# A change to a kernel

A Trainium2 kernel in Tile. Each change is traced through the code before it is run; then its result is given, and at the end why.

## The inputs

From the reference program:

~~~python
D_MODEL = 1024
BATCH = 1
SEQ = 512
DEPTH = 1
MEM_LEN = 256
HEAD_DIM = 64
N_MIXERS = 4
MIX_W = 256
Q_BLOCK = 128
NSA_HEADS = 4
NSA_KV_HEADS = 2
NSA_GROUP = NSA_HEADS // NSA_KV_HEADS
CMP_LEN = 32
CMP_STRIDE = 16
CMP_HID = 256
SEL_BLOCK = 64
SEL_TOPK = 8
WINDOW = 512
FORCE_SCORE = 1e4
SB_HEADS = 4
RNN_W = 256
RNN_BLOCKS = 4
RNN_BW = RNN_W // RNN_BLOCKS
CONV_W = 4
LRU_C = 8.0
MLA_HEADS = 4
MLA_Q_RANK = 192
MLA_KV_RANK = 128
MLA_NOPE = 64
MLA_ROPE = 32
MLA_V = 64
ROPE_THETA = 10000.0
X_HEADS = 4
X_HEAD_DIM = 128
N_GROUPS = 4
EXPERTS_PER_GROUP = 8
N_EXPERTS = N_GROUPS * EXPERTS_PER_GROUP
TOPK_IN_GROUP = 2
D_EXPERT = 512
EXPERT_CHUNK = 256
DN_ALPHA = (2.0 * DEPTH) ** 0.25
DN_BETA = (8.0 * DEPTH) ** -0.25
LN_EPS = 1e-5
RMS_EPS = 1e-6
IN_OFFSETS = tuple(int(o) for o in np.concatenate([[0], np.cumsum(IN_SPLITS)[:-1]]))
N_IN = sum(IN_SPLITS)
kernel_name = 'hybrid_nsa_sb_rglru_mla_hmoe_deepnorm'
~~~

The reference program's inputs, by name, type and shape:

~~~text
x: float32 [1, 512, 1024]
mem: float32 [1, 256, 1024]
w_in: float32 [1, 1024, 6764]
nsa_cmp_pos: float32 [1, 2, 32, 64]
nsa_cmp_w1: float32 [1, 2, 2048, 256]
nsa_cmp_w2: float32 [1, 2, 256, 64]
rnn_conv_w: float32 [1, 4, 256]
rnn_conv_b: float32 [1, 256]
rnn_ga_w: float32 [1, 4, 64, 64]
rnn_ga_b: float32 [1, 256]
rnn_gx_w: float32 [1, 4, 64, 64]
rnn_gx_b: float32 [1, 256]
rnn_lambda: float32 [1, 256]
mla_q_norm: float32 [1, 192]
mla_kv_norm: float32 [1, 128]
mla_w_uq: float32 [1, 192, 384]
mla_w_ukv: float32 [1, 128, 512]
w_branch: float32 [1, 4, 256, 1024]
w_out: float32 [1, 1024, 1024]
ln1_g: float32 [1, 1024]
ln1_b: float32 [1, 1024]
x_wq: float32 [1, 1024, 512]
x_wkv: float32 [1, 1024, 1024]
x_wo: float32 [1, 512, 1024]
ln2_g: float32 [1, 1024]
ln2_b: float32 [1, 1024]
moe_rg_w: float32 [1, 1024, 4]
moe_rg_b: float32 [1, 4]
moe_re_w: float32 [1, 1024, 32]
moe_re_b: float32 [1, 32]
moe_w_gu: float32 [1, 32, 1024, 1024]
moe_w_down: float32 [1, 32, 512, 1024]
ln3_g: float32 [1, 1024]
ln3_b: float32 [1, 1024]
~~~

## The kernel

This version passes the check below. Parts that the changes do not touch are left out, as marked.

~~~python
from contextlib import ExitStack
import numpy as np
import concourse.bass as bass
import concourse.bacc as bacc
import concourse.tile as tile
from concourse import mybir
from concourse.ap import dram_disjoint_views
from concourse.bass_utils import run_bass_kernel_spmd
F32 = mybir.dt.float32
F32R = mybir.dt.float32r
BF16 = mybir.dt.bfloat16
F16 = mybir.dt.float16
I32 = mybir.dt.int32
U32 = mybir.dt.uint32
AF = mybir.ActivationFunctionType
ALU = mybir.AluOpType
AX = mybir.AxisListType
PSUM = bass.MemoryType.PSUM
S = 512
D = 1024
NT = 4
NK = 8
E = 32
ALPHA = 2.0 ** 0.25
NEG = -1.0e30
SLOT = 64
SPAN = (0, 1), (0, 1, 2), (1, 2, 3), (2, 3)
RW = 40
IN_BUFS = 23
S_BUFS = 8
SW = 520
BR_BUFS = 4
_W = (256, 128, 128, 128, 128, 128, 128, 12, 256, 256, 256, 256, 256, 192, 128, 32, 4096)
_O = np.concatenate([[0], np.cumsum(_W)[:-1]]).astype(int)
(O_AQ, O_AKC, O_AVC, O_AKS, O_AVS, O_AKW, O_AVW, O_AG, O_BQ, O_BK, O_BV, O_CX, O_CG, O_DCQ, O_DCKV,
 O_DKR, O_MG) = [int(o) for o in _O]
N_IN = int(sum(_W))
T_KC, T_VC, T_Q0, T_Q1, T_KS, T_KW, T_MIX, T_BQ0, T_BQ1, T_BK0, T_BK1, T_CKV, T_CQ, T_X0, T_X1, T_G0, T_G1 = range(17)
def _r(a, n):
    return np.arange(a, a + n)
_TILES = [
    _r(O_AKC, 128), _r(O_AVC, 128), _r(O_AQ, 128), _r(O_AQ + 128, 128), _r(O_AKS, 128), _r(O_AKW, 128),
    np.concatenate([_r(O_DCQ + 128, 64), _r(O_DKR, 32), _r(O_AG, 12), np.full(20, N_IN)]),
    _r(O_BQ, 128), _r(O_BQ + 128, 128), _r(O_BK, 128), _r(O_BK + 128, 128),
    _r(O_DCKV, 128), _r(O_DCQ, 128),
    _r(O_CX, 128), _r(O_CX + 128, 128), _r(O_CG, 128), _r(O_CG + 128, 128),
]
_C_IDENT = 0
_C_ALIBI = 128
_C_CAUSAL = _C_ALIBI + 512
_C_SB1 = _C_CAUSAL + 512
_C_SB0 = _C_SB1 + 128
_C_END = _C_SB0 + 128
_C_CMP = _C_END
_C_ROPE = _C_CMP + 512
_C_PERM = _C_ROPE + 512
_C_ALL = _C_PERM + 128
_M_IOTA = 0
_M_IDX = 0
_M_GRP = 256
_M_SLOT = _M_GRP + 32
_M_LIM = _M_SLOT + 16
_M_END = _M_LIM + 8
_M_TRI = _M_END
_M_ALL = _M_TRI + 128
_P_CONVW = 0
_P_CONVB = 8
_P_GAB = 10
_P_GXB = 12
_P_LAM = 14
_P_QN = 16
_P_KVN = 18
_P_POS = 19
_P_W2 = 51
_P_END = _P_W2 + 256
def _constants():
    f = np.float32
    c = np.zeros((128, _C_ALL), f)
    p = np.arange(128)[:, None]
    j = np.arange(512)[None, :] - 384
    c[:, _C_IDENT:_C_IDENT + 128] = np.eye(128, dtype=f)
    c[:, _C_ALIBI:_C_ALIBI + 512] = np.where(j <= p, -0.25 * (p - j) * 8.0, NEG * 8.0)
    c[:, _C_CAUSAL:_C_CAUSAL + 512] = np.where(j <= p, 0.0, NEG * 8.0)
    k = np.arange(128)[None, :]
    c[:, _C_SB1:_C_SB1 + 128] = (k >= p)
    c[:, _C_SB0:_C_SB0 + 128] = (k < p)
    cb = np.full((128, 4, 4, 32), NEG * 8.0)
    blk = np.arange(31) * 16 + 31
    for q in range(4):
        for h in range(4):
            dist = (128 * q + p) - blk[None, :]
            cb[:, q, h, :31] = np.where(dist >= 0, -0.25 * dist * 8.0, NEG * 8.0)
    c[:, _C_CMP:_C_CMP + 512] = cb.reshape(128, 512)
    inv = np.power(f(10000.0), -np.arange(0, 32, 2, dtype=f) / f(32))
    ang = np.arange(512, dtype=f)[:, None] * inv[None, :]
    co, si = np.cos(ang).T, np.sin(ang).T
    c[64:80, _C_ROPE:_C_ROPE + 512] = co
    c[80:96, _C_ROPE:_C_ROPE + 512] = co
    c[96:112, _C_ROPE:_C_ROPE + 512] = -si
    c[112:128, _C_ROPE:_C_ROPE + 512] = si
    for i in range(32):
        c[64 + (i + 16) % 32, _C_PERM + 96 + i] = 1.0
    m = np.zeros((128, _M_ALL), f)
    m[:, _M_IOTA:_M_IOTA + 256] = np.arange(256)[None, :]
    m[:, _M_TRI:_M_TRI + 128] = (p < k)
    m[:, _M_GRP:_M_GRP + 32] = np.arange(32)[None, :] // 8
    m[:, _M_SLOT:_M_SLOT + 16] = p + 128 * np.arange(16)[None, :]
    m[:, _M_LIM:_M_LIM + 4] = (1.0, 1.0, -1.0, -1.0)
    m[:, _M_LIM + 4:_M_LIM + 8] = (-1.5, -2.5, 0.5, 1.5)
    return c, m
def _ktiles(w, n):
    k, c = w.shape
    return np.ascontiguousarray(w.reshape(k // 128, 128, c // n, n).transpose(2, 1, 0, 3))
def _prep(inp):
    g = {n: np.asarray(v) for n, v in inp.items()}
    f = np.float32
    a = {}
    a["cst"], a["mcst"] = _constants()
    x = g["x"][0]
    a["x"] = np.ascontiguousarray(x)
    a["xT"] = np.ascontiguousarray(x.T).reshape(8, 128, 512)
    w = np.concatenate([g["w_in"][0], np.zeros((D, 1), f)], 1)
    a["winf"] = np.stack([_ktiles(w[:, t], 128)[0].reshape(128, 1024) for t in _TILES])
    wv = w[:, np.concatenate([_r(O_AVS, 128), _r(O_AVW, 128), _r(O_BV, 256)])]
    a["wv"] = np.ascontiguousarray(wv.reshape(4, 2, 128, 512).transpose(0, 2, 1, 3)).reshape(4, 128, 1024)
    a["wing"] = _ktiles(g["w_in"][0][:, O_MG:], 128).reshape(32, 128, 1024)
    wb = g["w_branch"][0].reshape(4, 2, 128, 2, 4, 128)
    a["wbr"] = np.ascontiguousarray(wb.transpose(0, 3, 2, 4, 1, 5)).reshape(8, 128, 1024)
    wo = g["w_out"][0].reshape(4, 2, 128, 2, 512)
    a["wout"] = np.ascontiguousarray(wo.transpose(3, 0, 2, 1, 4)).reshape(8, 128, 1024)
    a["wq"] = _ktiles(g["x_wq"][0], 128).reshape(4, 128, 1024)
    a["wk"] = _ktiles(g["x_wkv"][0][:, :512], 128).reshape(4, 128, 1024)
    v = g["x_wkv"][0][:, 512:].reshape(4, 2, 128, 512)
    a["wxv"] = np.ascontiguousarray(v.transpose(0, 2, 1, 3)).reshape(4, 128, 1024)
    mt = g["mem"][0].T.reshape(2, 4, 128, 256)
    a["memT"] = np.ascontiguousarray(mt.transpose(0, 2, 1, 3)).reshape(2, 128, 1024)
    a["wxo"] = np.ascontiguousarray(g["x_wo"][0]).reshape(4, 128, 1024)
    for n in ("ln1", "ln2", "ln3"):
        a[n] = np.stack([g[n + "_g"][0], g[n + "_b"][0]])
    rw = np.concatenate([g["moe_rg_w"][0], np.zeros((D, 4), f), g["moe_re_w"][0]], 1)
    a["rw"] = np.ascontiguousarray(rw.reshape(8, 128, RW).transpose(1, 0, 2)).reshape(128, 8 * RW)
    a["gbt"] = np.concatenate([g[n][0].reshape(8, 128) for n in ("ln2_g", "ln2_b", "ln3_g", "ln3_b")]).T.copy()
    a["rb"] = np.concatenate([g["moe_rg_b"][0], np.full(4, -3.0e38, f), g["moe_re_b"][0]])[None, :]
    gu = g["moe_w_gu"][0].reshape(E, 4, 2, 128, 1024)
    a["gu"] = np.ascontiguousarray(gu.transpose(0, 1, 3, 2, 4)).reshape(E, 4, 128, 2048)
    dn = g["moe_w_down"][0].reshape(E, 4, 128, 2, 2, 256)
    a["dn"] = np.ascontiguousarray(dn.transpose(0, 3, 2, 4, 1, 5)).reshape(E, 2, 128, 2048)
    a["w1"] = np.ascontiguousarray(g["nsa_cmp_w1"][0].reshape(2, 4, 4, 128, 256).transpose(1, 0, 3, 2, 4)).reshape(8, 128, 1024)
    p = np.zeros((128, _P_END), f)
    p[:, _P_CONVW:_P_CONVW + 8] = g["rnn_conv_w"][0].reshape(4, 2, 128).transpose(2, 1, 0).reshape(128, 8)
    for o, n in ((_P_CONVB, "rnn_conv_b"), (_P_GAB, "rnn_ga_b"), (_P_GXB, "rnn_gx_b"), (_P_LAM, "rnn_lambda")):
        p[:, o:o + 2] = g[n][0].reshape(2, 128).T
    qn = g["mla_q_norm"][0]
    p[:, _P_QN] = qn[:128]
    p[:64, _P_QN + 1] = qn[128:]
    p[:, _P_KVN] = g["mla_kv_norm"][0]
    p[:, _P_POS:_P_POS + 32] = g["nsa_cmp_pos"][0].reshape(2, 16, 128).transpose(2, 0, 1).reshape(128, 32)
    w = np.zeros((128, 2, 2, 128), f)
    for o, n in enumerate(("rnn_ga_w", "rnn_gx_w")):
        for i in range(4):
            t, s = divmod(i, 2)
            w[64 * s:64 * s + 64, o, t, 64 * s:64 * s + 64] = g[n][0][i]
    w2 = np.zeros((128, 3, 512), f)
    uq = g["mla_w_uq"][0].reshape(192, 4, 96)
    uq = np.concatenate([uq, uq[:, :, 80:96], uq[:, :, 64:80]], 2).reshape(192, 512)
    w2[:, 0] = uq[:128]
    w2[:64, 1] = uq[128:]
    ukv = g["mla_w_ukv"][0].reshape(128, 4, 128)
    w2[:, 2, :256] = ukv[:, :, :64].reshape(128, 256)
    w2[:, 2, 256:] = ukv[:, :, 64:].reshape(128, 256)
    a["wsm"] = np.stack([w2[:, :2].reshape(128, 1024),
                         np.concatenate([w2[:, 2], w.reshape(128, 512)], 1)])
    p[:, _P_W2:_P_W2 + 256] = g["nsa_cmp_w2"][0].reshape(2, 2, 128, 64).transpose(2, 0, 1, 3).reshape(128, 256)
    a["prm"] = p
    return a
def f32(ap):
    return ap.bitcast(F32)
class K:
    def __init__(self, tc, a, dbg=None):
        self.tc, self.nc, self.a, self.dbg = tc, tc.nc, a, dbg or {}
        self.n = 0
    def t(self, pool, shape, dt=F32, tag=None, bufs=None):
        self.n += 1
        kw = {} if bufs is None else {"bufs": bufs}
        return pool.tile(shape, dt, tag=tag, name=f"{tag}_{self.n}", **kw)
    def pool(self, st, name, bufs=1, **kw):
        return st.enter_context(self.tc.tile_pool(name=name, bufs=bufs, **kw))
    def dump(self, name, ap):
        if name in self.dbg:
            self.nc.sync.dma_start(self.dbg[name], ap)
    def raw(self, src, wp=None):
        t = self.t(wp or self.wp, [128, 1024], F32, "raw", 3)
        self.nc.sync.dma_start(t, src)
        return t
    def split(self, h, l, src):
        self.nc.scalar.activation(h, src, AF.Copy)
        self.nc.vector.tensor_tensor(l, src, f32(h), op=ALU.subtract)
    def wsplit(self, src, pool=False, r=None, wp=None):
        r = self.raw(src, wp) if r is None else r
        h = self.t(wp or self.wp, [128, 1024], F32R, "wh", 2 if wp is None else 3)
        l = self.t(wp or self.wp, [128, 1024], F32R, "wl", 2 if wp is None else 3)
        self.nc.scalar.activation(h, r, AF.Copy)
        (self.nc.gpsimd if pool else self.nc.vector).tensor_tensor(l, r, f32(h), op=ALU.subtract)
        return h, l
    def recip(self, t):
        for i in range(0, t.shape[1], 128):
            self.nc.vector.reciprocal(t[:, i:i + 128], t[:, i:i + 128])
    def mm(self, out, lhsT, rhs, start, stop):
        self.nc.tensor.matmul(out, lhsT, rhs, start=start, stop=stop, skip_group_check=True)
    def mm3(self, out, pairs, start=True, stop=True):
        n = len(pairs)
        for s in range(3):
            for i, (lh, ll, rh, rl) in enumerate(pairs):
                self.mm(out, ll if s == 2 else lh, rl if s == 1 else rh, start and s == 0 and i == 0,
                        stop and s == 2 and i == n - 1)
    def build(self):
        with ExitStack() as st:
            self.base = self.pool(st, "base")
            self.ident = self.t(self.base, [128, 128], F32, "ident")
            self.wp = self.pool(st, "wp")
            self.front()
            self.right = self.pool(st, "right", side="right")
            self.engines = {e.engine for e in (self.nc.tensor, self.nc.vector, self.nc.scalar)}
            with ExitStack() as order:
                self.mid(st, order)
                self.moe(st, order)
    def front(self):
        nc, a = self.nc, self.a
        with ExitStack() as st:
            cp = self.pool(st, "fconst")
            ip = self.pool(st, "fin")
            fp = self.pool(st, "fwork")
            ps = self.pool(st, "fps", space=PSUM)
# ... lines 234 to 277 left out
    def cc(self, o, n):
        return self.cst[:, o - 128:o - 128 + n]
    def pp(self, o, n=1):
        return self.prm[:, o:o + n]
# ... lines 282 to 286 left out
        def weight(i, half):
            r, h, l = [z[:, 512 * half:512 * half + 512] for z in w[i]]
            nc.sync.dma_start(r, a["winf"][(T_KC, T_VC)[i]][:, 512 * half:512 * half + 512])
            nc.scalar.activation(h, r, AF.Copy)
            (nc.gpsimd if i else nc.vector).tensor_tensor(l, r, f32(h), op=ALU.subtract)
        def column(k):
            r = self.t(self.ip, [128, 512], F32, "in", IN_BUFS)
            nc.sync.dma_start(r, a["xT"][k])
            self.split(self.XH[:, k, :], self.XL[:, k, :], r)
# ... lines 296 to 306 left out
    def first_proj(self, w):
        ps = [self.t(self.ps, [128, 512], F32, "mm", 3) for _ in range(2)]
        for i in range(2):
            for k in range(NK):
                _, h, l = [z[:, 128 * k:128 * k + 128] for z in w[i]]
                for s, (x, y) in enumerate(((h, self.XH), (h, self.XL), (l, self.XH))):
                    self.mm(ps[i], x, y[:, k, :], k == 0 and s == 0, k == NK - 1 and s == 2)
        return ps
    def proj(self, t, r=None):
        h, l = self.wsplit(self.a["winf"][t], r=r)
        ps = self.t(self.ps, [128, 512], F32, "mm", 3)
        self.mm3(ps, [(h[:, 128 * k:128 * k + 128], l[:, 128 * k:128 * k + 128], self.XH[:, k, :], self.XL[:, k, :])
                      for k in range(NK)])
        return ps
    def copy_out(self, ps, tag=None, bufs=None):
        t = self.t(self.ip, [128, 512], F32, tag, bufs) if tag else self.t(self.fp, [128, SW], F32, "S", S_BUFS)[:, :512]
        self.nc.scalar.activation(t, ps, AF.Copy)
        return t
    def stack_q(self, ps, scales=(1.0, 1.0)):
        nc = self.nc
        out = []
        for i in range(2):
            own, oth = slice(64 * i, 64 * i + 64), slice(64 - 64 * i, 128 - 64 * i)
            s = self.t(self.ip, [128, 512], F32R, "in", IN_BUFS)
            nc.scalar.activation(s[own], ps[own], AF.Copy, scale=scales[i])
            nc.vector.scalar_tensor_tensor(s[oth], ps[own], scales[i], f32(s[own]), op0=ALU.mult, op1=ALU.subtract)
            out.append(s)
        return out
# ... lines 335 to 347 left out
    def nsa_gates(self):
        nc = self.nc
        p = self.t(self.ps, [128, 512], F32, "t", 2)
        for q in range(NT):
            nc.tensor.transpose(p[:, 128 * q:128 * q + 128], self.tmix[:, 128 * q:128 * q + 128], self.ident)
        g = self.t(self.cp, [128, 4, 12], F32, "g12")
        nc.scalar.activation(g, p.rearrange("p (q c) -> p q c", c=128)[:, :, 96:108], AF.Tanh, scale=0.5)
        nc.vector.tensor_scalar(g, g, 0.5, 0.5, op0=ALU.mult, op1=ALU.add)
        self.g12 = g
# ... lines 357 to 369 left out
    def gelu2(self, x, n):
        nc = self.nc
        s = self.stile()[:, :n]
        nc.scalar.activation(s, x, AF.Square)
        nc.vector.tensor_scalar(s, s, 0.044715, 1.0, op0=ALU.mult, op1=ALU.add)
        nc.vector.tensor_tensor(s, s, x, op=ALU.mult)
        nc.scalar.activation(s, s, AF.Tanh, scale=float(np.sqrt(2.0 / np.pi)))
        nc.vector.scalar_tensor_tensor(s, s, 1.0, x, op0=ALU.add, op1=ALU.mult)
        return s
    def stile(self):
        return self.t(self.fp, [128, SW], F32, "S", S_BUFS)
# ... lines 381 to 404 left out
    def compress_hidden(self, c):
        ph = self.chid
        r = [[], []]
        for j in range(2):
            for i in range(2):
                t = self.t(self.ip, [128, 512], F32, "in", IN_BUFS)
                self.nc.sync.dma_start(t, self.a["w1"][2 * c + i][:, 512 * j:512 * j + 512])
                r[i].append(t)
        for j in range(4):
            for i in range(2):
                self.mm(ph[64 * i:64 * i + 64, 0:256], self.cw[i][c // 2][:, 4 * (c % 2) + j].rearrange("p g c -> p (g c)"),
                        r[i][j // 2][:, 256 * (j % 2):256 * (j % 2) + 256], c == 0 and j == 0, c == 3 and j == 3)
    def compress(self):
        nc, fp = self.nc, self.fp
# ... lines 419 to 495 left out
        tiles = []
# ... lines 497 to 513 left out
    def score64(self, qs, kh, kl):
        def f(q):
            n = max(256, 128 * (q + 1))
            ps = self.t(self.ps, [128, 512], F32, "s", 2)
            for i, k in enumerate((kh, kl)):
                self.mm(ps[:, :n], qs[:, 128 * q:128 * q + 128], k[:, :n], i == 0, i == 1)
            return ps
        return f
    def pv_pair(self, o, pairs, value, start, stop):
        for n, kt in enumerate((2, 3, 1, 0)):
            for i in (1, 0):
                self.mm(o[64 * i:64 * i + 64, 128 * kt:512], value(i, kt), pairs[i][kt][1], start and n == 0, stop and n == NT - 1)
    def branch(self, o):
        h = self.t(self.fp, [128, 512], F32R, "brh", BR_BUFS)
        l = self.t(self.fp, [128, 512], F32R, "brl", BR_BUFS)
        self.split(h, l, o)
        return h, l
# ... lines 531 to 543 left out
    def sb_proj(self):
        qs = self.stack_q(self.proj(T_BQ0)) + self.stack_q(self.proj(T_BQ1))
        ks = self.stack_k(self.proj(T_BK0)) + self.stack_k(self.proj(T_BK1))
        return qs, ks
# ... lines 548 to 669 left out
                def score(q, qh=qh, ql=ql, kh=khs[h], kl=kls[h]):
                    n = max(256, 128 * (q + 1))
                    sp = self.t(ps, [128, 512], F32, "s", 2)
                    tk = slice(128 * q, 128 * q + 128)
                    self.mm3(sp[:, :n], [(qh[0:96, tk], ql[0:96, tk], kh[0:96, :n], kl[0:96, :n])])
                    return sp
# ... lines 676 to 785 left out
    def mixed(self, mix):
        nc = self.nc
        self.XH = self.t(self.base, [128, 8, 512], F32R, "XH")
        self.XL = self.t(self.base, [128, 8, 512], F32R, "XL")
        for d in range(8):
            nc.scalar.activation(self.XH[:, d, :], mix[d], AF.Copy, scale=0.5)
            nc.vector.scalar_tensor_tensor(self.XL[:, d, :], mix[d], 0.5, f32(self.XH[:, d, :]), op0=ALU.mult, op1=ALU.subtract)
    def load_ln(self, pool, name, tag=None, bufs=None, queue=None):
        src = self.a[name]
        out = []
        for i in range(2):
            t = self.t(pool, [128, 1024], F32, tag[i] if tag else f"ln{i}", bufs)
            (queue or self.nc.gpsimd).dma_start(t, bass.AP(tensor=src.tensor, offset=src.offset + 1024 * i, ap=[[0, 128], [1, 1024]]))
            out.append(t)
        return out
    def residual(self, stat, q, ch, p, scale):
        z = self.xt[q][:, 512 * ch:512 * ch + 512]
        self.nc.vector.scalar_tensor_tensor(z, z, scale, p, op0=ALU.mult, op1=ALU.add, accum_out=stat[:, ch:ch + 1])
    def norm_whole(self, z, stat, scr):
        nc = self.nc
        c = lambda i: stat[:, i:i + 1]
        nc.vector.tensor_scalar(c(2), c(0), c(1), -1.0 / D, op0=ALU.add, op1=ALU.mult)
        nc.scalar.activation(scr, z, AF.Square, bias=c(2), accum_out=c(3))
        nc.vector.tensor_scalar(c(4), c(3), 1.0 / D, 1e-5, op0=ALU.mult, op1=ALU.add)
        nc.gpsimd.tensor_tensor(c(5), c(4), self.mhalf, op=ALU.pow)
    def norm_square(self, stat, q, ch, scr):
        c = lambda i: stat[:, i:i + 1]
        if ch == 0:
            self.nc.vector.tensor_scalar(c(8), c(0), -2.0 / D ** 1.5, None, op0=ALU.mult)
        cs = slice(512 * ch, 512 * ch + 512)
        self.nc.scalar.activation(scr, self.xt[q][:, cs], AF.Square, scale=D ** -0.5, bias=c(8), accum_out=c(3 + ch))
    def norm_stats(self, stat):
        nc = self.nc
        c = lambda i: stat[:, i:i + 1]
        nc.vector.tensor_tensor(c(9), c(1), c(0), op=ALU.subtract)
        nc.vector.tensor_scalar(c(2), c(0), c(1), -1.0 / D, op0=ALU.add, op1=ALU.mult)
        nc.vector.tensor_scalar(c(7), c(9), -1.0 / D ** 2, None, op0=ALU.mult)
        nc.vector.tensor_scalar(c(7), c(9), c(7), 1e-5, op0=ALU.mult, op1=ALU.add)
    def norm_rstd(self, stat):
        nc = self.nc
        c = lambda i: stat[:, i:i + 1]
        nc.vector.scalar_tensor_tensor(c(3), c(3), c(7), c(4), op0=ALU.add, op1=ALU.add)
        nc.gpsimd.tensor_tensor(c(5), c(3), self.mhalf, op=ALU.pow)
        nc.gpsimd.tensor_tensor(c(6), c(2), c(5), op=ALU.mult)
    def norm_apply(self, z, stat, gb):
        nc = self.nc
        c = lambda i: stat[:, i:i + 1]
        for h in range(2):
            cs = slice(512 * h, 512 * h + 512)
            nc.vector.scalar_tensor_tensor(z[:, cs], z[:, cs], c(2), gb[0][:, cs], op0=ALU.add, op1=ALU.mult)
            nc.vector.scalar_tensor_tensor(z[:, cs], z[:, cs], c(5), gb[1][:, cs], op0=ALU.mult, op1=ALU.add)
    def gains(self, ps, ch, src=None):
        src = self.gba if src is None else src
        out = []
        for i in range(2):
            p = self.t(ps, [128, 512], F32, "s", 2)
            for k in range(4):
                r = NK * i + 4 * ch + k
                self.mm(p[:, 128 * k:128 * k + 128], src[:, r:r + 1].to_broadcast([128, 128]), self.ident, True, True)
            out.append(p)
        return out
    def rejoin(self, qs):
        for q in qs:
            self.xt[q] = self.t(self.right, [128, 1024], F32, f"xt{q}", 1)
            self.nc.gpsimd.indirect_dma_start(out=self.xt[q], out_offset=None, in_=self.zd[:, :],
                                              in_offset=bass.IndirectOffsetOnAxis(ap=self.idx[:, q:q + 1], axis=0))
    def respread(self, qs):
        if qs[0] == 0:
            self.XH, self.XL = [[self.t(self.wp, [128, 1024], F32R, tag, 2) for _ in range(2)] for tag in ("wh", "wl")]
        elif qs[0] == 2:
            base = self.t(self.base, [128, 4, 1024], F32R, "XH")
            self.XH += [base[:, 0, :], base[:, 2, :]]
            self.XL += [base[:, 1, :], base[:, 3, :]]
        for q in qs:
            self.nc.scalar.activation(self.XH[q], self.xt[q], AF.Copy)
            self.nc.vector.tensor_tensor(self.XL[q], self.xt[q], f32(self.XH[q]), op=ALU.subtract)
    def regain(self, ch, gb, qs):
        for q in qs:
            z = self.xt[q][:, 512 * ch:512 * ch + 512]
            self.nc.vector.tensor_tensor(z, z, gb[0], op=ALU.mult)
            self.nc.vector.tensor_tensor(z, z, gb[1], op=ALU.add)
    def mid(self, outer, order):
# ... lines 868 to 880 left out
        with ExitStack() as st:
# ... lines 882 to 891 left out
            XH, XL = self.XH, self.XL
            with ExitStack() as sw:
                pre = self.pool(sw, "pre", side="right")
                def product(acc, w, kk, q):
                    tk, (h, l) = slice(128 * q, 128 * q + 128), w
                    self.mm3(acc, [(XH[:, 2 * kk + i, tk], XL[:, 2 * kk + i, tk], h[:, 512 * i:512 * i + 512],
                                    l[:, 512 * i:512 * i + 512]) for i in range(2)], start=kk == 0, stop=kk == 3)
                def chunk(j):
                    return self.wsplit(a["wout"][j], wp=pre if 3 <= j < 7 else None)
# ... lines 901 to 940 left out
            TH = self.t(self.base, [128, 8, 512], F32R, "XH")
            TL = self.t(self.base, [128, 8, 512], F32R, "XL")
# ... lines 943 to 970 left out
            def run(g):
                for _ in g:
                    pass
            qs = []
            def project(f):
                h, l = ws[f]
                p = self.t(ps, [128, 512], F32, "acc", 4)
                for s in range(3):
                    for k in range(NK):
                        self.mm(p, (l if s == 2 else h)[:, 128 * k:128 * k + 128], (TL if s == 1 else TH)[:, k, :],
                                s == 0 and k == 0, s == 2 and k == NK - 1)
                        if s == 1 and k == 3:
                            yield
                qh, ql = [self.t(mp, [128, 512], F32R, t, 3) for t in ("qh", "ql")] if f else qhl
                self.split(qh, ql, p)
                qs.append((qh, ql))
            probs = {}
            raws = {}
            def score(f):
                products(f)
                soften(f)
# ... lines 992 to 1035 left out
            def attend(f):
                po = self.t(ps, [128, 512], F32, "acc", 4)
                for m in range(2):
                    self.mm(po, vm[:, m, 128 * f:128 * f + 128], probs[f][m], m == 0, m == 1)
                self.split(oh[:, f, :], ol[:, f, :], po[:, :384])
                self.split(oh3[:, f, :], ol3[:, f, :], po[:, 384:])
            acc, wide = {}, []
            def widen(k, pool):
                if k < 2:
                    h = self.t(self.wp, [128, 1024], F32R, "wh", 2)
                    l = self.t(self.wp, [128, 1024], F32R, "wl", 2)
                else:
                    h, l = base[:, 2 * k - 4, :], base[:, 2 * k - 3, :]
                nc.scalar.activation(h, raw[k], AF.Copy)
                (nc.gpsimd if pool else nc.vector).tensor_tensor(l, raw[k], f32(h), op=ALU.subtract)
                wide.append((h, l))
            def out(q, ch, ks, tag="acc"):
                cs = slice(512 * ch, 512 * ch + 512)
                tk, oq = (slice(0, 128), (oh3, ol3)) if q == 3 else (slice(128 * q, 128 * q + 128), (oh, ol))
                if (q, ch) not in acc:
                    acc[q, ch] = self.t(ps, [128, 512], F32, tag, 4 if tag == "acc" else 2)
                for k in ks:
                    h, l = wide[k]
                    for s in range(3):
                        self.mm(acc[q, ch], oq[s == 2][:, k, tk], (l if s == 1 else h)[:, cs],
                                k == 0 and s == 0, k == 3 and s == 2)
            run(project(0))
            ws.append(self.wsplit(a["wq"][2]))
# ... lines 1064 to 1103 left out
            def rest(q, ch):
                self.residual(stat[q], q, ch, acc[q, ch], ALPHA)
                square(q, ch)
            def square(q, ch):
                self.norm_square(stat[q], q, ch, self.t(mq, [128, 1024], BF16, "sq")[:, :512])
                if ch == 1:
                    self.norm_stats(stat[q])
            def turn_z(q, ch):
                if ch == 0:
                    zT[q] = self.t(mq, [128, 8, 128], F32, "zT", 2)
                p = self.t(ps, [128, 512], F32, "t", 2)
                for k in range(4):
                    kk = 4 * ch + k
                    nc.tensor.transpose(p[:, 128 * k:128 * k + 128], self.xt[q][:, 128 * kk:128 * kk + 128], self.ident)
                nc.scalar.activation(zT[q][:, 4 * ch:4 * ch + 4, :], p.rearrange("p (k c) -> p k c", c=128), AF.Copy)
            def logits(q, ks=range(NK)):
                if q not in pls:
                    pls[q] = pls[q - 1][:, 256:512] if q % 2 else self.t(ps, [128, 512], F32, "s", 2)
                for k in ks:
                    self.mm(pls[q][:, :RW], zT[q][:, k, :], rw[:, k, :], k == 0, k == NK - 1)
            def spread(q):
                z = self.xt[q]
                nc.scalar.activation(z, z, AF.Identity, scale=stat[q][:, 5:6], bias=stat[q][:, 6:7])
                nc.scalar.dma_start(self.zd[128 * q:128 * q + 128, :], z)
                nc.scalar.activation(self.XH[q], z, AF.Copy)
            def lower(q):
                nc.vector.tensor_tensor(self.XL[q], self.xt[q], f32(self.XH[q]), op=ALU.subtract)
            def pick(q):
                return self.route(mq, q, pls[q][:, :RW], rb, stat[q])
            def choose(*g, n=99):
                while g and n:
                    g = [r for r in g if next(r, self) is None]
                    n -= 1
            hot = {}
            def mark(q):
                yield from self.place(mq, q, pls[q][:, 128:128 + E])
                hot[q] = yield from self.onehot_steps(q, self.sid[q], 256)
# ... lines 1141 to 1145 left out
            def layer(k):
                for t in late:
                    out(*t, [k])
# ... lines 1149 to 1228 left out
    def records(self, pool, tag):
        self.rec = self.t(pool, [128, NT, 8], F32, tag)
        self.eidx = [self.rec[:, q, 0:2] for q in range(NT)]
        self.rk = [self.rec[:, q, 2:4] for q in range(NT)]
        self.w = self.rec[:, :, 4:6]
# ... lines 1234 to 1254 left out
    def parts(self, src, t, r):
        nc = self.nc
        nc.vector.tensor_copy(t[:, 0], src)
        for i in (1, 2):
            nc.vector.tensor_tensor(r, r if i == 2 else src, t[:, i - 1], op=ALU.subtract)
            nc.vector.tensor_copy(t[:, i], r)
        return t
# ... lines 1262 to 1278 left out
    def sort_records(self, ps):
        p = self.t(ps, [128, 512], F32, "s", 2)
        for t in range(NT):
            for q in range(NT):
                self.mm(p[:, 24 * t:24 * t + 24].rearrange("p (i c) -> p i c", c=8), self.perm[q][:, 128 * t:128 * t + 128],
                        self.rec3[:, :, q], q == 0, q == NT - 1)
        return p
# ... lines 1286 to 1383 left out
    def count(self, mp, ps):
        nc = self.nc
        p = self.t(ps, [128, 512], F32, "s", 2)
        self.mm(p[:, 0:NT], self.tri[:, 128:129].to_broadcast([128, 128]), self.bad, True, True)
        more = self.t(mp, [128, 2], F32, "more")
        nc.vector.tensor_reduce(more[:, 0:1], p[:, 0:NT], axis=AX.X, op=ALU.max)
        nc.vector.tensor_scalar(more[:, 1:2], more[:, 0:1], 0.0, float(S), op0=ALU.is_gt, op1=ALU.mult)
        nc.vector.tensor_tensor(more[:, 0:1], self.most, more[:, 1:2], op=ALU.add)
        nc.vector.tensor_copy(self.cnt, more[:, 0:1])
# ... lines 1393 to 1409 left out
    def slot_rows(self, mp, p):
        nc = self.nc
        span = SPAN[p // 4]
        cs = slice(128 * span[0], 128 * span[-1] + 128)
        c = self.mc[:, _M_SLOT + p:_M_SLOT + p + 1]
        ohT = self.t(mp, [128, 512], F32R, "ohT", 2)
        ws = self.t(mp, [128, 3], F32, "ws", 3)
        nc.vector.tensor_scalar(ohT[:, cs], self.rows[0][:, cs], c, None, op0=ALU.is_equal)
        nc.vector.scalar_tensor_tensor(ohT[:, cs], self.rows[1][:, cs], c, f32(ohT[:, cs]), op0=ALU.is_equal, op1=ALU.add)
        for j in range(2):
            e = self.t(self.m0, [128, 512], F32, "wt", 2)
            nc.vector.scalar_tensor_tensor(e[:, cs], self.rows[j][:, cs], c, self.rows[2 + j][:, cs], op0=ALU.is_equal, op1=ALU.mult, accum_out=ws[:, j:j + 1])
        nc.vector.tensor_tensor(ws[:, 2:3], ws[:, 0:1], ws[:, 1:2], op=ALU.add)
        return ohT, ws[:, 2:3]
    def onehot_steps(self, q, rel, n):
        nc = self.nc
        oh = self.t(self.m0, [128, 256], F32R, f"oh{q}", 1)[:, :n]
        io = self.mc[:, _M_IOTA:_M_IOTA + n]
        t = self.t(self.m0, [128, 512], F32, "wt", 2)[:, :256][:, :n]
        nc.vector.tensor_scalar(t, io, rel[:, 0:1], None, op0=ALU.is_equal)
        yield
        nc.vector.scalar_tensor_tensor(oh, io, rel[:, 1:2], t, op0=ALU.is_equal, op1=ALU.add)
        return oh
    def onehots(self, rel, n, tiles=range(NT)):
        steps = [self.onehot_steps(q, rel[q], n) for q in tiles]
        out = []
        for i in range(0, len(steps), 2):
            for g in steps[i:i + 2]:
                next(g)
            out += [self.last(g) for g in steps[i:i + 2]]
        return dict(zip(tiles, out))
    def last(self, g):
        try:
            while True:
                next(g)
        except StopIteration as e:
            return e.value
    def weigh(self, rel, n):
        nc = self.nc
        io = self.mc[:, _M_IOTA:_M_IOTA + n]
        wo = [self.t(self.m0, [128, 256], F32, f"oh{q}", 1)[:, :n] for q in range(NT)]
        for q in range(NT):
            t = [self.t(self.m0, [128, 512], F32, "wt", 2)[:, :256][:, :n] for _ in range(2)]
            for j in range(2):
                nc.vector.tensor_scalar(t[j], io, rel[q][:, j:j + 1], self.w[:, q, j:j + 1], op0=ALU.is_equal, op1=ALU.mult)
            nc.vector.tensor_tensor(wo[q], t[0], t[1], op=ALU.add)
        return wo
    def collect(self, oh, q, bs, blocks=None, first=0, final=NT - 1, parts=(0, 1)):
        for b in bs:
            p = (blocks or self.blocks)[b]
            for i in range(2):
                d = 2 * b + i
                for j in parts:
                    xs = (self.XH, self.XL)[j]
                    self.mm(p[:, i, :oh.shape[1]], xs[q][:, 128 * d:128 * d + 128], oh, q == first and i == 0 and j == 0, q == final and j == 1)
    def deliver(self, p, b, dst):
        for k, t in enumerate(dst):
            w = t.shape[2]
            for d in (2 * b, 2 * b + 1):
                self.nc.scalar.activation(t[:, d, :], p[:, d - 2 * b, w * k:w * k + w], AF.Identity,
                                          scale=self.gbt[:, d:d + 1], bias=self.gbt[:, NK + d:NK + d + 1])
    def gather(self, ps, oh, dst, work=iter(())):
        for b in range(4):
            p = self.t(ps, [128, 2, 256], F32, "acc", 4)
            for q in oh:
                self.collect(oh[q], q, [b], {b: p}, min(oh), max(oh))
            self.deliver(p, b, dst)
            next(work, None)
            next(work, None)
    def slots(self, mp, ps, wo, cols):
        nc = self.nc
        n = cols.stop - cols.start
        pt = self.t(ps, [128, 512], F32, "s", 2)
        for q in range(NT):
            nc.tensor.transpose(pt[:n, 128 * q:128 * q + 128], wo[q][:, cols], self.ident)
        ohT = self.t(mp, [128, 512], F32R, "ohT", 2)
        ws = self.t(mp, [128, 1], F32, "ws", 3)
        nc.scalar.activation(ohT[:n], pt[:n], AF.Copy, accum_out=ws[:n])
        nc.vector.tensor_scalar(ohT[:n], pt[:n], 0.0, None, op0=ALU.not_equal)
        return ohT, ws
    def combine(self, ps, rows, ohT, yh, yl, tiles=range(NT), wide=False, sums={}):
        for i in range(2 * len(tiles)):
            ch, q = i // len(tiles), tiles[i % len(tiles)]
            cs = slice(512 * ch, 512 * ch + 512)
            p = self.t(ps, [128, 512], F32, "acc", 4) if wide == 2 or wide and i % 4 > 1 else self.t(ps, [128, 512], F32, "s", 2)
            self.mm(p, ohT[:rows, 128 * q:128 * q + 128], yh[:rows, cs], True, False)
            self.mm(p, ohT[:rows, 128 * q:128 * q + 128], yl[:rows, cs], False, True)
            z = self.xt[q][:, cs]
            kw = {"accum_out": sums[q][:, ch:ch + 1]} if q in sums else {}
            self.nc.vector.scalar_tensor_tensor(z, z, 1.0, p, op0=ALU.mult, op1=ALU.add, **kw)
            yield
    def halves(self, mp):
        t = self.t(mp, [128, 1024], F32, "hh", 1)
        return t[:, :512], t[:, 512:]
    def load(self, u, slot):
        src, (lo, hi, whole) = self.src[u], slot
        self.got[u], self.slot[u] = (lo, hi), slot
        if whole is not None and u not in self.apart:
            self.nc.sync.dma_start(whole, src)
        else:
# ... lines 1510 to 1517 left out
    def pair(self, t):
        return t[:, 0:1024], t[:, 1024:2048], t
    def load_first(self):
# ... lines 1521 to 1525 left out
        self.got, self.slot, self.eaten, self.later = {}, {}, set(), []
        n = len(self.src)
        self.apart = {n - 2, n - 1}
        self.in_ring = [j for j in range(n) if j not in self.once and j not in self.again.values()]
        for j in self.in_ring[:len(self.homes)]:
            self.load(j, self.homes[self.ci]())
# ... lines 1532 to 1534 left out
    def eat(self, *us):
        self.eaten.update(us)
        size = len(self.homes)
        while self.ci < len(self.in_ring) and self.in_ring[self.ci - size] in self.eaten:
            self.load(self.in_ring[self.ci], self.homes[self.ci % size]())
            self.ci += 1
        for u in us:
            if u in self.again:
                self.load(self.again[u], self.slot[u])
    def hidden(self, pg, xg, p, k):
        us = [12 * p + 2 * (k // 2) + i for i in range(2)]
        for ch in range(2):
            for i in (1, 0):
                self.mm(pg[ch][64 * i:64 * i + 64], xg[:, k, 64 * i:64 * i + 64],
                        self.got[us[i]][k % 2][:, 512 * ch:512 * ch + 512], k == 0, k == NK - 1)
        if k % 2:
            self.eat(*us)
    def activate(self, mp, pg):
        h, hT = self.halves(mp)
        with self.tc.high_priority():
            self.nc.scalar.activation(h, pg[0], AF.Silu)
            self.nc.vector.tensor_tensor(h, h, pg[1], op=ALU.mult)
        return h, hT
    def turn(self, ps, h, hT):
        pt = self.t(ps, [128, 512], F32, "t", 2)
        with self.tc.high_priority():
            for k in range(4):
                self.nc.tensor.transpose(pt[:, 128 * k:128 * k + 128], h[:, 128 * k:128 * k + 128], self.ident)
            self.nc.scalar.activation(hT, pt, AF.Copy)
    def down(self, ps, hT, p):
        py = [self.t(ps, [128, 512], F32, "t", 2) for _ in range(2)]
        quarters = [y[:, 256 * i:256 * i + 256] for y in py for i in range(2)]
        for c in range(4):
            self.down_quarter(quarters, hT, p, c, (1, 0))
        return py
    def down_quarter(self, py, hT, p, c, experts):
        us = [12 * p + 8 + 2 * (c // 2) + i for i in range(2)]
        for k in range(4):
            for i in experts:
                self.mm(py[c][64 * i:64 * i + 64], hT[:, 128 * k + 64 * i:128 * k + 64 * i + 64],
                        self.got[us[i]][c % 2][:, 256 * k:256 * k + 256], k == 0, k == 3)
        if c % 2:
            self.eat(*[us[i] for i in experts])
    def scaled(self, py, ws):
        nc = self.nc
        yh = self.t(self.m2, [128, 1024], F32R, "yh", 1)
        yl = self.t(self.m2, [128, 1024], F32R, "yl", 1)
        for ch in range(2):
            cs = slice(512 * ch, 512 * ch + 512)
            nc.scalar.activation(yh[:, cs], py[ch], AF.Copy, scale=ws)
            nc.vector.scalar_tensor_tensor(yl[:, cs], py[ch], ws, f32(yh[:, cs]), op0=ALU.mult, op1=ALU.subtract)
        return yh, yl
    def ship(self, q):
        o, ix, z = self.views.pop(), self.idx[:, q:q + 1], self.xt[q]
        self.nc.gpsimd.indirect_dma_start(out=o, out_offset=bass.IndirectOffsetOnAxis(ap=ix, axis=0), in_=z, in_offset=None)
    def settle(self, q, stat):
        for ch in range(2):
            self.norm_square(stat, q, ch, self.t(self.m0, [128, 512], F32, "wt", 2))
        self.norm_stats(stat)
        self.norm_rstd(stat)
        self.norm_apply(self.xt[q], stat, self.gb3)
        self.ship(q)
    def finish(self, mp, ps, hT, p, ohT, ws):
        nc = self.nc
        y = [self.t(self.m2, [128, 2, 2, 256], F32R, tag, 1) for tag in ("yh", "yl")]
        stat = self.t(mp, [128, 16, 2], F32, "stat")
        span = SPAN[-1]
        v = lambda i: stat[:, i]
        c = lambda i, q: stat[:, i, q - span[0]:q - span[0] + 1]
        py, acc = {}, {}
        def down(b):
            py[b] = self.t(ps, [128, 512], F32, "ts"[b % 2], 2)[:, :256]
            self.down_quarter(py, hT, p, b, (1, 0))
        def scale(b):
            o = y[b % 2][:, b // 2]
            nc.scalar.activation(o[:, 0], py[b], AF.Copy, scale=ws)
            nc.vector.scalar_tensor_tensor(o[:, 1], py[b], ws, f32(o[:, 0]), op0=ALU.mult, op1=ALU.subtract)
        def spill(b):
            t = self.t(ps, [128, 512], F32, "acc", 4)
            acc[b] = [t[:, 256 * n:256 * n + 256] for n in range(2)]
            for i in range(2):
                for n, q in enumerate(span):
                    self.mm(acc[b][n], ohT[:, 128 * q:128 * q + 128], y[b % 2][:, b // 2, i], i == 0 and n == 0, i == 1)
        def add(b):
            for n, q in enumerate(span):
                z = self.xt[q][:, 256 * b:256 * b + 256]
                nc.vector.scalar_tensor_tensor(z, z, 1.0, acc[b][n], op0=ALU.mult, op1=ALU.add, accum_out=c(b, q))
        def square(b):
            for q in span:
                nc.scalar.activation(self.t(self.m0, [128, 512], F32, "wt", 2)[:, :256], self.xt[q][:, 256 * b:256 * b + 256], AF.Square,
                                     scale=D ** -0.5, bias=c(4, q), accum_out=c(5 + b, q))
        def tt(o, x, y, op):
            nc.vector.tensor_tensor(v(o), v(x), v(y), op=op)
        def stt(o, x, s, y, op0, op1):
            nc.vector.scalar_tensor_tensor(v(o), v(x), s, v(y), op0=op0, op1=op1)
        down(0)
        scale(0)
        down(1)
        scale(1)
        spill(0)
        add(0)
        nc.vector.tensor_scalar(v(4), v(0), -4.0 / D ** 1.5, None, op0=ALU.mult)
        square(0)
        down(2)
        spill(1)
        scale(2)
        add(1)
        square(1)
        tt(9, 0, 1, ALU.add)
        spill(2)
        down(3)
        add(2)
        scale(3)
        square(2)
        tt(9, 9, 2, ALU.add)
        nc.vector.tensor_scalar(v(9), v(9), -1.0 / D, None, op0=ALU.mult)
        stt(10, 4, -D ** 0.5, 9, ALU.mult, ALU.add)
        stt(5, 5, 1e-5, 6, ALU.add, ALU.add)
        spill(3)
        add(3)
        square(3)
        stt(9, 3, -1.0 / D, 9, ALU.mult, ALU.add)
        stt(10, 3, -1.0 / D, 10, ALU.mult, ALU.add)
        tt(5, 5, 7, ALU.add)
        stt(10, 10, -1.0, 10, ALU.mult, ALU.mult)
        gb = self.gb3
        def part(q, h):
            cs = slice(512 * h, 512 * h + 512)
            return self.xt[q][:, cs], gb[0][:, cs], gb[1][:, cs]
        def centre(q, h):
            z, g, _ = part(q, h)
            nc.vector.scalar_tensor_tensor(z, z, c(9, q), g, op0=ALU.add, op1=ALU.mult)
        def apply(q, h):
            z, _, b = part(q, h)
            nc.vector.scalar_tensor_tensor(z, z, c(11, q), b, op0=ALU.mult, op1=ALU.add)
        tt(5, 5, 10, ALU.add)
        centre(span[0], 0)
        tt(5, 5, 8, ALU.add)
        nc.gpsimd.tensor_tensor(v(11), v(5), self.mhalf.to_broadcast([128, 2]), op=ALU.pow)
        centre(span[0], 1)
        centre(span[1], 0)
        for h in range(2):
            apply(span[0], h)
        self.ship(span[0])
        centre(span[1], 1)
        for h in range(2):
            apply(span[1], h)
        self.ship(span[1])
    def overflow(self, m1, mp, ps):
        nc, tc, a = self.nc, self.tc, self.a
        most = nc.values_load(self.cnt[0:1, 0:1], min_val=0, max_val=2 * S)
        with tc.If(most > SLOT):
            off = self.t(mp, [128, 1], F32, "off")
            eid = self.t(mp, [128, 1], F32, "eid")
            nc.vector.memset(off, 0.0)
            with tc.For_i(SLOT, most, SLOT):
                nc.vector.tensor_scalar(off, off, float(SLOT), None, op0=ALU.add)
                nc.vector.memset(eid, 0.0)
                with tc.For_i(0, E, 1) as e:
                    self.overflow_expert(m1, mp, ps, off, eid, a["gu"][bass.ds(e, 1)], a["dn"][bass.ds(e, 1)])
                    nc.vector.tensor_scalar(eid, eid, 1.0, None, op0=ALU.add)
    def overflow_expert(self, m1, mp, ps, off, eid, gu, dn):
        nc = self.nc
        rel = [self.t(mp, [128, 2], F32, f"rel{q}", 2) for q in range(NT)]
        for q in range(NT):
            nc.vector.tensor_scalar(rel[q], self.eidx[q], eid, -1.0e6, op0=ALU.is_equal, op1=ALU.mult)
            nc.vector.scalar_tensor_tensor(rel[q], self.rk[q], off, rel[q], op0=ALU.subtract, op1=ALU.add)
            nc.vector.tensor_scalar(rel[q], rel[q], 1.0e6, None, op0=ALU.add)
        oh = self.onehots(rel, SLOT)
        xg = self.t(mp, [128, 8, 128], F32, "xg", 2)[:, :, :SLOT]
        self.gather(ps, oh, [xg])
        wo = self.weigh(rel, SLOT)
        ohT, ws = self.slots(m1, ps, wo, slice(0, SLOT))
        def stream(src, n, width, parts):
            for c in range(n):
                w = self.t(self.m2, [128, 1024], F32, ("yh", "yl")[c % 2], 1)
                nc.gpsimd.dma_start(w, src[0, c // 2, :, 1024 * (c % 2):1024 * (c % 2) + 1024])
                for i in range(1024 // width):
                    out, lhs, start, stop = parts(c, i)
                    self.mm(out[:SLOT], lhs, w[:, width * i:width * i + width], start, stop)
        pg = [self.t(ps, [128, 512], F32, "acc", 4) for _ in range(2)]
        stream(gu, NK, 512, lambda c, i: (pg[i], xg[:, c, :], c == 0, c == NK - 1))
        h, hT = self.halves(mp)
        nc.scalar.activation(h[:SLOT], pg[0][:SLOT], AF.Silu)
        nc.vector.tensor_tensor(h[:SLOT], h[:SLOT], pg[1][:SLOT], op=ALU.mult)
        pt = self.t(ps, [128, 512], F32, "s", 2)
        for k in range(4):
            nc.tensor.transpose(pt[:, SLOT * k:SLOT * k + SLOT], h[:SLOT, 128 * k:128 * k + 128], self.ident[:SLOT, :SLOT])
        nc.scalar.activation(hT[:, :4 * SLOT], pt[:, :4 * SLOT], AF.Copy)
        py = [self.t(ps, [128, 512], F32, "t", 2) for _ in range(2)]
        stream(dn, 4, 256, lambda c, k: (py[c // 2][:, 256 * (c % 2):256 * (c % 2) + 256], hT[:, SLOT * k:SLOT * k + SLOT], k == 0, k == 3))
        yh = self.t(self.m2, [128, 1024], F32R, "yh", 1)
        yl = self.t(self.m2, [128, 1024], F32R, "yl", 1)
        for ch in range(2):
            cs = slice(512 * ch, 512 * ch + 512)
            nc.scalar.activation(yh[:SLOT, cs], py[ch][:SLOT], AF.Copy, scale=ws[:SLOT])
            nc.vector.scalar_tensor_tensor(yl[:SLOT, cs], py[ch][:SLOT], ws[:SLOT], f32(yh[:SLOT, cs]), op0=ALU.mult, op1=ALU.subtract)
        for _ in self.combine(ps, SLOT, ohT, yh, yl):
            pass
    def moe(self, st, order):
        nc, ps = self.nc, self.ops
        self.ci = 0
        self.views = dram_disjoint_views(self.a["out"], 4)
        pool = lambda name: self.pool(st, name, reuse_waits="tile")
        rings = [pool("ringC"), pool("ringD")]
        self.m2 = pool("moe2")
        mp = m1 = pool("moe1")
        whole = [self.t(self.ringA, [128, 2048], F32, f"ring{i}") for i in range(4)]
        self.lone.append(self.t(self.ringA, [128, 1024], F32, "ring4"))
        whole += [*[self.t(self.ringB, [128, 2048], F32, f"ring{i}") for i in range(3)], self.left[:, 0, :], self.left[:, 1, :]]
        tail = [self.t(r, [128, 2048], F32, f"ring{i}") for r, n in zip(rings, (4, 1)) for i in range(n)]
        split = [(self.lone[i], self.lone[j], None) for i, j in ((4, 0), (1, 2))]
        ring = [self.pair(t) for t in whole[:7]] + split[:1] + [self.pair(t) for t in whole[7:]] + split[1:] + [self.pair(t) for t in tail]
        self.homes = [lambda s=s: s for s in ring]
        one = lambda pool, tag, bufs=1: self.t(pool, [128, 1024], F32, tag, bufs)
        held = []
        def part(i):
            if not held:
                held.append(self.t(self.base, [128, 4, 1024], F32, "XH").rearrange("p (a b) c -> p a (b c)", b=2))
            return self.pair(held[0][:, i, :])
        self.once = {7: lambda: (self.lone[3], one(mp, "hh"), None), 8: lambda: (one(self.m2, "yh"), one(self.m2, "yl"), None),
                     9: lambda: (one(self.right, "xt0"), one(self.right, "xt1"), None),
                     10: lambda: (one(self.wp, "wh", 2), one(self.wp, "wl", 2), None),
                     11: lambda: (one(self.wp, "wh", 2), one(self.wp, "wl", 2), None),
                     21: lambda: part(0), 22: lambda: part(1), 23: lambda: (one(self.right, "xt2"), one(self.right, "xt3"), None)}
        self.again = {21: 36, 22: 37, 23: 38}
        n = E // 2
        def prep(qd):
            if qd:
                nc.vector.tensor_scalar(self.sids, self.sids, -256.0, None, op0=ALU.add)
            return self.onehots(self.sid, 256, SPAN[qd // 2])
        def fetch(oh, work):
            xg = [self.t(mp, [128, 8, 128], F32, "xg", 2) for _ in range(2)]
            self.gather(ps, oh, xg, work)
            return xg
        self.load_first()
        xgs = [self.t(mp, [128, 8, 128], F32, "xg", 2) for _ in range(2)]
        for b in range(4):
            self.deliver(self.blocks[b], b, xgs)
        self.route_weights(m1, self.sp_counts)
        self.permutation(m1)
        done = None
        stats = self.t(m1, [128, 2, 10], F32, "st")
        stats = [stats[:, q] for q in (0, 1)]
        sums = {7: {0: stats[0]}, 11: {1: stats[1]}}
        for p in range(n):
            span = SPAN[(p - 1) // 4] if p else ()
            work = iter(()) if done is None else self.combine(ps, 128, *done, tiles=span, wide=1 + (p == 1), sums=sums.get(p - 1, {}))
            if p == n // 2 - 1:
                ohT, ws = self.slot_rows(m1, p)
                for _ in work:
                    pass
                self.overflow(m1, mp, ps)
            pg = [self.t(ps, [128, 512], F32, "acc" if p else "t", 4 if p else 2) for _ in range(2)]
            for k in range(NK):
                self.hidden(pg, xgs[p % 2], p, k)
                if p and k == 0 and p != n // 2 - 1:
                    ohT, ws = self.slot_rows(m1, p)
                if p % 2 and p + 1 < n and k == 3:
                    oh = prep((p + 1) // 2)
                if p == 3 and k == 3:
                    self.rejoin((2, 3))
                if p == n - 1 and k in (3, 5):
                    next(work)
                    next(work)
            if p == 1:
                self.respread((0, 1))
            h, hT = self.activate(mp, pg)
            if p == 0:
                rec = self.sort_records(ps)
            elif p == 1:
                gb = self.gains(ps, 0)
            else:
                for _ in range(4):
                    next(work, None)
            self.turn(ps, h, hT)
            if p == n - 1:
                self.finish(mp, ps, hT, p, ohT, ws)
                break
            if p == 0:
                self.use_records(m1, rec, ps)
            elif p == 1:
                self.regain(0, gb, (0, 1))
            else:
                for _ in work:
                    pass
            if p == 1:
                py = self.down(ps, hT, p)
            if p in (3, 4):
                self.respread((p - 1,))
            if p == 3:
                py = self.down(ps, hT, p)
            if p % 2 and p + 1 < n:
                xgs = fetch(oh, iter(()))
            if p == 1:
                gb = self.gains(ps, 1)
                self.regain(1, gb, (0, 1))
                for _ in work:
                    pass
            if p not in (1, 3):
                py = self.down(ps, hT, p)
            if p == 0:
                self.token_rows(m1, ps)
                ohT, ws = self.slot_rows(m1, p)
                self.rejoin((0, 1))
            done = (ohT, *self.scaled(py, ws))
            if p == 4:
                for ch in range(2):
                    self.regain(ch, self.gains(ps, ch), (2, 3))
            if p == 8:
                self.gb3 = [self.t(self.wp, [128, 1024], F32, tag, 2) for tag in ("wh", "wl")]
                for ch in range(2):
                    for t, g in zip(self.gb3, self.gains(ps, ch, self.gbt[:, 2 * NK:])):
                        nc.scalar.activation(t[:, 512 * ch:512 * ch + 512], g, AF.Copy)
            if p in (9, 13):
                self.settle(p // 12, stats[p // 12])
        order.close()
_IN = ("cst", "mcst", "x", "xT", "winf", "wv", "wing", "wbr", "wout", "wq", "wk", "wxv", "memT", "wxo", "ln1", "ln2", "ln3",
       "rw", "rb", "gbt", "gu", "dn", "w1", "prm", "wsm")
def kernel(**inputs):
    arrays = _prep(inputs)
    nc = bacc.Bacc("TRN2", target_bir_lowering=False, num_devices=1, dynamic_dma_scratch_size=1024)
    a = {n: nc.dram_tensor(n, arrays[n].shape, F32, kind="ExternalInput").ap() for n in _IN}
    a["out"] = nc.dram_tensor("out", (S, D), F32, kind="ExternalOutput").ap()
    with tile.TileContext(nc, schedule_with_timeline_sim=True) as tc:
        K(tc, a).build()
    r = run_bass_kernel_spmd(nc, [arrays], core_ids=[0])
    return r.results[0]["out"].reshape(1, S, D)
~~~

## The check

Each version is built for the chip and then run in the instruction-level simulator with its race detector on. The run must end, and the outputs must be finite and agree with the reference within bounds. A version can fail by a data race, a semaphore race, a deadlock, NaN or inf, wrong values, a read of memory that it has not written, or a refusal by the build. The simulator fills memory that was never written with NaN and refuses most reads of bytes that still belong to an earlier tile. Tile gives a tile its slot at its first write; tiles of one tag take their slots in the order in which the code first writes them, while other ready work may be reordered; a deadlock over slots is found when the kernel is built. The race detector takes semaphore waits and drains, with what follows from them, as order. Queue order serves between TensorE's matmuls and transposes, except in the row-tile case below; on another engine it does not order a compute instruction's write after an earlier compute instruction's read, whatever the distance. It also counts as data races, when nothing orders them, two engines on one PSUM bank and 32-partition quadrant, reads included; two matmuls from different row tiles of one tiling mode into one bank and quadrant; and two Pool instructions in which different Q7 cores both read or both write the same 16 partitions, the cores being counted from each operand's start partition. A wait on an engine's compute instruction covers its earlier compute instructions. Most reads of SBUF or PSUM bytes last written under another tensor's name are refused, padding included.

## Change 1, to the kernel above

~~~diff
--- before.py
+++ after.py
@@ -30,6 +30,7 @@
 S_BUFS = 8
 SW = 520
 BR_BUFS = 4
+OVER = 6
 _W = (256, 128, 128, 128, 128, 128, 128, 12, 256, 256, 256, 256, 256, 192, 128, 32, 4096)
 _O = np.concatenate([[0], np.cumsum(_W)[:-1]]).astype(int)
 (O_AQ, O_AKC, O_AVC, O_AKS, O_AVS, O_AKW, O_AVW, O_AG, O_BQ, O_BK, O_BV, O_CX, O_CG, O_DCQ, O_DCKV,
@@ -1780,7 +1781,7 @@
         for p in range(n):
             span = SPAN[(p - 1) // 4] if p else ()
             work = iter(()) if done is None else self.combine(ps, 128, *done, tiles=span, wide=1 + (p == 1), sums=sums.get(p - 1, {}))
-            if p == n // 2 - 1:
+            if p == OVER:
                 ohT, ws = self.slot_rows(m1, p)
                 for _ in work:
                     pass
@@ -1788,7 +1789,7 @@
             pg = [self.t(ps, [128, 512], F32, "acc" if p else "t", 4 if p else 2) for _ in range(2)]
             for k in range(NK):
                 self.hidden(pg, xgs[p % 2], p, k)
-                if p and k == 0 and p != n // 2 - 1:
+                if p and k == 0 and p != OVER:
                     ohT, ws = self.slot_rows(m1, p)
                 if p % 2 and p + 1 < n and k == 3:
                     oh = prep((p + 1) // 2)
~~~

### Trace

1. The diff, hunk by hunk.
   - Hunk 1 adds the module constant `OVER = 6`. It touches no memory.
   - Hunk 2 replaces `p == n // 2 - 1` by `p == OVER` around the early `slot_rows`, the draining of `work` and `self.overflow(m1, mp, ps)`. It affects tags `ohT`, `ws`, `wt`, `oh0..3`, `xg`, `hh`, `yh`, `yl` and PSUM tags `acc`, `s`, `t`.
   - Hunk 3 makes the same substitution in the guard of the `slot_rows` call at `k == 0`.

2. The old value: `n = E // 2` is 16, so `n // 2 - 1` is 7. The overflow block moves from before pass 7's `hidden` to before pass 6's. Hunks 2 and 3 agree: pass 6 calls `slot_rows` once early, and pass 7 once at k = 0. No pass lacks `ohT, ws`.

3. Does overflow have all four row tiles at pass 6? `rejoin((2, 3))` runs at p = 3. `respread((p - 1,))` runs at p = 3 for tile 2 and at p = 4 for tile 3. `regain` for (2, 3) runs at the end of p = 4. So `xt`, `XH` and `XL` exist for q = 0..3 before p = 6. This closes.

4. Does it disturb the sums? `sums = {7: ..., 11: ...}` are consumed when p - 1 is 7 or 11, at p = 8 and p = 12. `settle` runs at p = 9 and 13. Overflow at p = 6 still precedes both, so its additions to `z` are in the final sums. The overflow combine passes no `sums`. This closes.

5. One-buffer tags. `oh0`, `oh1` and `oh2` are last made by `prep` at p = 5, k = 3, and read by `fetch` at p = 5; the next `prep` is at p = 7, k = 3. At p = 6 these slots are free. `yh`/`yl` from pass 5 are read by `combine`, and `for _ in work: pass` drains it before overflow. `hh` of pass 5 was last read by `down` at p = 5.

6. `ohT` has two slots: pass 5's is read out by the drained `work`, pass 6's stays live, and overflow's `slots` takes the other. It fits.

7. `xg` has two slots, and `mp = m1 = pool("moe1")` is one pool. Who holds them at p = 6? `if p % 2 and p + 1 < n: xgs = fetch(oh, iter(()))` runs at odd p. At p = 5 it makes two tiles: `xgs[0]` for pass 6 and `xgs[1]` for pass 7, since `self.hidden(pg, xgs[p % 2], p, k)` selects by parity. At the old place, p = 7, `xgs[0]` had already been read by pass 6's `hidden`, so one slot was free and only `xgs[1]` was live.

8. At the new place `xgs[0]` is still to be read by pass 6's `hidden` and `xgs[1]` by pass 7's; both follow the block in the code. `overflow_expert` asks for `xg = self.t(mp, [128, 8, 128], F32, "xg", 2)[:, :, :SLOT]`, the third live tile of a two-slot tag. Its first write is `deliver` in `self.gather(ps, oh, [xg])`, which needs a slot from one of those two.

9. Might pass 6's `hidden` be moved ahead to free `xgs[0]`? It writes `pg`, tiles of tag `acc`, asked for after overflow's own `acc` tiles. Tiles of one tag are first written in code order, so pass 6's `pg` follows the overflow's `pg`, whose matmuls read the overflow `xg`. The `If` block is also scheduled as a unit. So overflow's `xg` waits for `xgs[0]`'s release, that release waits for pass 6's `hidden`, and that waits behind the overflow's `pg`. The cycle is closed.

10. Can a run without overflow avoid it? `with tc.If(most > SLOT)` is decided at run time, but the slots are assigned at build time for the block's body. The data therefore do not matter.

11. Remaining places: `eat` and the ring order are unchanged, because overflow streams through `yh`/`yl`. `load` and `route_weights` are partly left out, and nothing here rests on them.

12. Weighing: the data arguments of steps 3 to 6 hold, and no new unordered access was found. The `xg` shortage of steps 7 to 9 is certain on every schedule and is met while slots are assigned, before any value is computed. The forecast is a deadlock over slots at build.

Verdict before the run: it deadlocks (chance of passing: 4 in 100).

### Result

The version deadlocked.

~~~text
DeadlockException: Deadlock detected!
Tile xg_1275_6657 (needed by I-6595, BassTileConditionalBlock from kernel.py::1687) is waiting for a slot of tag 'xg' of pool 'moe1' (bufs=2); all of that tag's slots are held by xg_1241_6433, xg_1242_6434.
If the tiles on a line above must be live at the same time, raise bufs= for their tag or give some of them another tag.
  line 1860, in kernel: with tile.TileContext(nc, schedule_with_timeline_sim=True) as tc:
~~~

## Trying a fix

Steps 7 to 9 found it: `xg_1275_6657` is the `overflow_expert` tile, `xg_1241_6433` and `xg_1242_6434` are `fetch`'s pair for passes 6 and 7. The repair supplies a third place; `hh`, equally large and unused until `halves`, adds no space.

~~~diff
--- before.py
+++ after.py
@@ -1703,5 +1703,5 @@
             nc.vector.tensor_scalar(rel[q], rel[q], 1.0e6, None, op0=ALU.add)
         oh = self.onehots(rel, SLOT)
-        xg = self.t(mp, [128, 8, 128], F32, "xg", 2)[:, :, :SLOT]
+        xg = self.t(mp, [128, 8, 128], F32, "hh", 1)[:, :, :SLOT]
         self.gather(ps, oh, [xg])
         wo = self.weigh(rel, SLOT)
~~~

Pass 5's `hh` is last read by `down`, so its slot is free. The overflow `xg` is last read by the `gu` matmuls, and `halves` first writes its tile from their finished `pg`; no cycle forms. Both tiles take 4 KiB per partition, so the pool does not grow. The risk is another slot shortage hidden at pass 6, but `ohT`, `yh`, `yl` and the PSUM tags stand as they did at pass 7. Chance of passing: 90 in 100.

The patched version passed the check.

The pass confirms that `hh` supplies the missing place and that no second slot shortage stood behind it at pass 6; it was not run on a chip. Whether the check's data entered the `If` is not shown. The patch cures the fault and keeps `OVER = 6`. It adds one order inside the body: the first write to the `halves` tile reads only `pg[0]`, but it now also waits for the last matmul into `pg[1]`, which reads `xg` too. The loop's back edge already parts one expert from the next.

## Why change 1 failed

The deciding rule is the check's own: Tile gives a tile its slot at its first write, and tiles of one tag are first written in code order. A third tile of a two-slot tag is therefore safe only where the last read of one of the earlier pair can come before the third tile's first write: it stands earlier in the code, or it waits for nothing that is ordered behind that write. Before the change the block stood at p = 7, an odd pass, and pass 6's `hidden` had already consumed `xgs[0]`.

On a chip. The build stops while the instructions are being ordered, so no program exists and nothing reaches a chip.

The trace in hindsight. Steps 7 to 9 decided it: at an even pass the fetched pair is wholly unread, and the block needs a third tile. Step 3's timing and step 5's reading of `hh`, `yh` and `yl` also hold, and the patched version rests on the latter. Step 9's circle over `acc` is the trace's own reasoning; the message prints only the `xg` wait and its holders. The result settles that no reordering freed a slot.

To carry over. When a block that allocates from a shared tag is moved between passes of a loop that fetches tiles in pairs, count at the new place how many of the pair are still unread and cannot be read ahead of the block, and compare that plus the block's own need with the tag's `bufs`.
